# A change to a kernel

A Trainium2 kernel in Tile. Each change is traced through the code before it is run; then its result is given, and at the end why.

## The inputs

From the reference program:

~~~python
D_MODEL = 2048
BATCH = 1
SEQ = 256
DEPTH = 1
HEAD_DIM = 128
MIX_WIDTH = D_MODEL
N_HEADS_TOTAL = MIX_WIDTH // HEAD_DIM
N_HEADS_SB = N_HEADS_TOTAL // 2
N_HEADS_DIL = N_HEADS_TOTAL - N_HEADS_SB
SB_WIDTH = N_HEADS_SB * HEAD_DIM
DIL_WIDTH = N_HEADS_DIL * HEAD_DIM
IN_WIDTH = 3 * (SB_WIDTH + DIL_WIDTH)
IN_SPLITS = (SB_WIDTH, 2 * SB_WIDTH, 3 * SB_WIDTH, 3 * SB_WIDTH + DIL_WIDTH, 3 * SB_WIDTH + 2 * DIL_WIDTH)
D_FF = -(-8 * D_MODEL // (3 * 256)) * 256
PLI_DIM = 256
BLOCK = 128
DIL_GROUPS = ((128, 1), (512, 4), (2048, 16))
NUM_BUCKETS = 32
MAX_DISTANCE = 2048
RMS_EPS = 1e-6
kernel_name = "hybrid_stickbreak_dilated_sandwich_trunk"
_first_inputs = setup_inputs
_narrow_inputs = setup_inputs
_drawn_inputs = setup_inputs
def setup_inputs(seed: int = 0) -> dict:
    key = jax.random.key(seed)
    ks = jax.random.split(key, 15)
    def normal(k, shape, scale):
        return jax.random.normal(k, shape, jnp.float32) * scale
    def gain(k, shape):
        return 1.0 + normal(k, shape, 0.01)
    return {
        "x": normal(ks[0], (BATCH, SEQ, D_MODEL), 1.0),
        "p": normal(ks[1], (DEPTH, BATCH, SEQ, PLI_DIM), 1.0),
        "ln_mix_pre": gain(ks[2], (DEPTH, D_MODEL)),
        "w_in": normal(ks[3], (DEPTH, D_MODEL, IN_WIDTH), D_MODEL ** -0.5),
        "ln_head": gain(ks[4], (DEPTH, MIX_WIDTH)),
        "w_out": normal(ks[5], (DEPTH, MIX_WIDTH, D_MODEL), MIX_WIDTH ** -0.5),
        "ln_mix_post": gain(ks[6], (DEPTH, D_MODEL)),
        "rel_bias": normal(ks[7], (NUM_BUCKETS, N_HEADS_DIL), 0.5),
        "ln_ffn_pre": gain(ks[8], (DEPTH, D_MODEL)),
        "w_gate_up": normal(ks[9], (DEPTH, D_MODEL, 2 * D_FF), D_MODEL ** -0.5),
        "w_down": normal(ks[10], (DEPTH, D_FF, D_MODEL), D_FF ** -0.5),
        "ln_ffn_post": gain(ks[11], (DEPTH, D_MODEL)),
        "ln_pli": gain(ks[12], (DEPTH, D_MODEL)),
        "w_pli_gate": normal(ks[13], (DEPTH, D_MODEL, D_MODEL), D_MODEL ** -0.5),
        "w_pli_proj": normal(ks[14], (DEPTH, PLI_DIM, D_MODEL), PLI_DIM ** -0.5),
    }
def setup_inputs(seed=0):
    import zlib
    import numpy as np
    out = dict(_first_inputs(seed))
    spreads = {}
    factors = {'ln_mix_pre': 4.869,
     'ln_head': 7.251,
     'ln_mix_post': 6.985,
     'ln_ffn_pre': 7.126,
     'ln_ffn_post': 8.0,
     'ln_pli': 8.0}
    for name, (base, spread) in spreads.items():
        noise = np.random.default_rng([zlib.crc32(name.encode()), seed]).standard_normal(out[name].shape)
        drawn = base * np.exp(spread * noise) if base else spread * noise
        out[name] = jnp.asarray(drawn.astype(out[name].dtype))
    for name, factor in factors.items():
        out[name] = (out[name] * factor).astype(out[name].dtype)
    return out
def setup_inputs(seed=0):
    out = dict(_narrow_inputs(seed))
    wider = {'ln_head': 5.19,
     'ln_mix_post': 5.03,
     'ln_ffn_pre': 6.04,
     'ln_ffn_post': 8.74,
     'ln_pli': 12.0}
    for name, times in wider.items():
        mean = out[name].mean()
        out[name] = (mean + times * (out[name] - mean)).astype(out[name].dtype)
    return out
def setup_inputs(seed=0):
    import zlib
    import numpy as np
    out = dict(_drawn_inputs(seed))
    spreads = {}
    factors = {}
    for name, (base, spread) in spreads.items():
        noise = np.random.default_rng([zlib.crc32(name.encode()), seed]).standard_normal(out[name].shape)
        drawn = base * np.exp(spread * noise) if base else spread * noise
        out[name] = jnp.asarray(drawn.astype(out[name].dtype))
    for name, factor in factors.items():
        out[name] = (out[name] * factor).astype(out[name].dtype)
    return out
~~~

## The kernel

This version passes the check below.

~~~python
import math
from collections import deque
from contextlib import ExitStack, nullcontext
import concourse.bass as bass
import concourse.tile as tile
from concourse import mybir
from concourse.masks import make_identity
from concourse._compat import with_exitstack
F32 = mybir.dt.float32
BF16 = mybir.dt.bfloat16
F32R = mybir.dt.float32r
AF = mybir.ActivationFunctionType
ALU = mybir.AluOpType
P = 128
T = 2
D = 2048
KC = D // P
NB = 512
HD = 128
NH = 8
DFF = 5632
EPS = 1e-6
BIG = 1e30
KG = 2
WEIGHT_AHEAD = 200
CHAIN_AHEAD = 1000
TAIL = 2
FRONT = 2
@with_exitstack
def kernel_body(
    ctx: ExitStack,
    tc: tile.TileContext,
    x: bass.AP,
    p: bass.AP,
    ln_mix_pre: bass.AP,
    w_in: bass.AP,
    ln_head: bass.AP,
    w_out: bass.AP,
    ln_mix_post: bass.AP,
    rel_bias: bass.AP,
    ln_ffn_pre: bass.AP,
    w_gate_up: bass.AP,
    w_down: bass.AP,
    ln_ffn_post: bass.AP,
    ln_pli: bass.AP,
    w_pli_gate: bass.AP,
    w_pli_proj: bass.AP,
    xT: bass.AP,
    pT: bass.AP,
    gains: bass.AP,
    onehot: bass.AP,
    addc: bass.AP,
    out: bass.AP,
):
    nc = tc.nc
    x, p, w_in, w_out = x[0], p[0, 0], w_in[0], w_out[0]
    w_gate_up, w_down, w_pli_gate, w_pli_proj = w_gate_up[0], w_down[0], w_pli_gate[0], w_pli_proj[0]
    out = out[0]
    const = ctx.enter_context(tc.tile_pool(name="const", bufs=1))
    wp = ctx.enter_context(tc.tile_pool(name="wp", bufs=4))
    small = ctx.enter_context(tc.tile_pool(name="small", bufs=4))
    dram = ctx.enter_context(tc.tile_pool(name="dram", bufs=1, space=bass.MemoryType.DRAM))
    ps_m = ctx.enter_context(tc.tile_pool(name="ps_m", bufs=4, space=bass.MemoryType.PSUM))
    ps_t = ctx.enter_context(tc.tile_pool(name="ps_t", bufs=2, space=bass.MemoryType.PSUM))
    ps_a = ctx.enter_context(tc.tile_pool(name="ps_a", bufs=2, space=bass.MemoryType.PSUM))
    hT_hi = const.tile([P, KC, T, P], F32R, name="hT_hi")
    hT_lo = const.tile([P, KC, T, P], F32R, name="hT_lo")
    y_sb = const.tile([P, T, D], F32, name="y_sb")
    gpost = const.tile([P, D], F32, name="gpost")
    junk = const.tile([P, NB], BF16, name="junk")
    ident = const.tile([P, P], F32, name="ident")
    gT = const.tile([P, 64], F32, name="gT")
    pT_hi = const.tile([P, 2, T, P], F32R, name="pT_hi")
    pT_lo = const.tile([P, 2, T, P], F32R, name="pT_lo")
    x_v = x.rearrange("(t q) d -> q t d", q=P)
    out_v = out.rearrange("(t q) d -> q t d", q=P)
    def load_w(src, k0, n0, parts=1, gain=None):
        with tc.high_priority(offset=WEIGHT_AHEAD):
            raw = wp.tile([P, KG, NB], F32, name="wraw", bufs=4)
            hi = wp.tile([P, KG, NB], F32R, name="whi", bufs=5)
            lo = wp.tile([P, KG, NB], F32R, name="wlo", bufs=5)
            kp = KG // parts
            for i in range(parts):
                sl = slice(i * kp, (i + 1) * kp)
                k1 = (k0 + i * kp) * P
                nc.sync.dma_start(
                    out=raw[:, sl], in_=src[k1:k1 + kp * P, n0:n0 + NB].rearrange("(c q) n -> q c n", q=P))
            for i in range(parts):
                sl = slice(i * kp, (i + 1) * kp)
                if gain is None:
                    nc.scalar.copy(hi[:, sl], raw[:, sl])
                    nc.vector.tensor_tensor(lo[:, sl], raw[:, sl], hi[:, sl].bitcast(F32), ALU.subtract)
                    continue
                for c in range(i * kp, (i + 1) * kp):
                    g = gT[:, gain + k0 + c:gain + k0 + c + 1]
                    nc.scalar.activation(out=hi[:, c], in_=raw[:, c], func=AF.Copy, scale=g)
                    nc.vector.scalar_tensor_tensor(
                        out=lo[:, c], in0=raw[:, c], scalar=g, in1=hi[:, c].bitcast(F32),
                        op0=ALU.mult, op1=ALU.subtract)
        return hi, lo
    pending = deque()
    clock = [0]
    def tick(n=1):
        for _ in range(n):
            clock[0] += 1
            if pending and pending[0][1]():
                pending.popleft()[0]()
    def later(fn, ready=lambda: True, first=False):
        (pending.appendleft if first else pending.append)((fn, ready))
    def after(n):
        at = clock[0] + n
        return lambda: clock[0] >= at
    class Chunk:
        def __init__(self, aT, src, k0, nk, n0, gain=None):
            self.gain = gain
            self.aT, self.src, self.k0, self.nk, self.n0 = aT, src, k0, nk, n0
            self.pm = [ps_m.tile([P, NB], F32, name="pm") for _ in range(T)]
            self.w = {}
        def load(self, g, parts=1):
            self.w[g] = load_w(self.src, self.k0 + g * KG, self.n0, parts, self.gain)
        def mm(self, t, g):
            a_hi, a_lo = self.aT
            hi, lo = self.w[g]
            for c in range(KG):
                for a, b in ((a_hi, hi), (a_hi, lo), (a_lo, hi)):
                    nc.tensor.matmul(
                        self.pm[t], lhsT=a[:, g * KG + c, t, :], rhs=b[:, c, :],
                        start=g == 0 and c == 0 and a is a_hi and b is hi,
                        stop=g * KG + c == self.nk - 1 and a is a_lo)
        def step(self, g, parts=1):
            self.load(g, parts)
            for t in range(T):
                self.mm(t, g)
            tick()
    def gemm(aT, src, k0, nk, n0, evac, front=0, tail=0, before=None, gain=None):
        c = Chunk(aT, src, k0, nk, n0, gain)
        ng = nk // KG
        for g in range(front):
            c.load(g)
        for t in range(T):
            for g in range(front):
                c.mm(t, g)
        for g in range(front, ng - tail):
            parts = before(g) if before else None
            c.step(g, parts or 1)
        for g in range(ng - tail, ng):
            c.load(g)
        for t in range(T):
            for g in range(ng - tail, ng):
                c.mm(t, g)
            with tc.high_priority(offset=CHAIN_AHEAD) if tail else nullcontext():
                evac(t, c.pm[t])
    nc.scalar.dma_start(out=gT, in_=gains)
    nc.scalar.preload_act_table_set("natural_log_exp_and_others")
    nc.vector.memset(junk, 0.0)
    warm = ps_m.tile([P, NB], F32, name="pm")
    for _ in range(10):
        nc.tensor.matmul(warm, lhsT=junk[:, 0:P], rhs=junk, start=True, stop=True)
    make_identity(nc, ident)
    G_PRE, G_HEAD, G_FFN, G_PLI = 0, 16, 32, 48
    mhalf = const.tile([P, T], F32, name="mhalf")
    nc.gpsimd.memset(mhalf, -0.5)
    def sum_squares():
        ss = small.tile([P, 5], F32, name="ss")
        nc.vector.memset(ss[:, 4:5], EPS)
        return ss
    def rsqrt(ss, n):
        r = small.tile([P, n], F32, name=f"rs{n}")
        nc.gpsimd.tensor_tensor(r, ss, mhalf[:, 0:n], ALU.pow)
        return r
    def token_rs(x_sb, t):
        ss = sum_squares()
        for c in range(4):
            nc.scalar.activation(
                out=junk, in_=x_sb[:, t, c * NB:(c + 1) * NB], func=AF.Square,
                scale=1.0 / math.sqrt(D), accum_out=ss[:, c:c + 1])
        s1 = small.tile([P, 1], F32, name="s1")
        nc.vector.tensor_reduce(s1, ss, axis=mybir.AxisListType.X, op=ALU.add)
        return rsqrt(s1, 1)
    def split_T(x_sb, t, c):
        pt = ps_t.tile([P, NB], F32, name="pt")
        for k in range(4):
            nc.tensor.transpose(
                out=pt[:, k * P:(k + 1) * P], in_=x_sb[:, t, (c * 4 + k) * P:(c * 4 + k + 1) * P], identity=ident)
        ptv = pt.rearrange("q (k m) -> q k m", m=P)
        ks = slice(c * 4, (c + 1) * 4)
        nc.scalar.copy(hT_hi[:, ks, t, :], ptv)
        nc.vector.tensor_tensor(hT_lo[:, ks, t, :], ptv, hT_hi[:, ks, t, :].bitcast(F32), ALU.subtract)
    def post_norm(x_sb, t, ssy):
        s1 = small.tile([P, 1], F32, name="s1")
        nc.vector.tensor_reduce(s1, ssy, axis=mybir.AxisListType.X, op=ALU.add)
        r = rsqrt(s1, 1)
        for c in range(4):
            sl = slice(c * NB, (c + 1) * NB)
            nc.vector.scalar_tensor_tensor(
                out=x_sb[:, t, sl], in0=y_sb[:, t, sl], scalar=r, in1=x_sb[:, t, sl], op0=ALU.mult, op1=ALU.add)
            split_T(x_sb, t, c)
    hT = (hT_hi, hT_lo)
    with tc.tile_pool(name="mixed", bufs=1) as mixed:
        oT_hi = mixed.tile([P, KC, T, P], F32R, name="oT_hi")
        oT_lo = mixed.tile([P, KC, T, P], F32R, name="oT_lo")
        attn = ExitStack()
        mix = attn.enter_context(tc.tile_pool(name="mix", bufs=1, side="right"))
        mix2 = attn.enter_context(tc.tile_pool(name="mix2", bufs=2, side="right"))
        tmp = attn.enter_context(tc.tile_pool(name="tmp", bufs=7, side="right"))
        bias = mix.tile([P, NH, 2 * P], F32, name="bias")
        rs, rsq = [], []
        xT_sb = y_sb.rearrange("q t (k m) -> q (t k) m", m=T * P)
        def load_x(g):
            with tc.high_priority(offset=WEIGHT_AHEAD):
                ks = slice(g * KG, (g + 1) * KG)
                nc.sync.dma_start(out=xT_sb[:, ks], in_=xT[:, ks])
                for kk in range(ks.start, ks.stop):
                    g_col = gT[:, G_PRE + kk:G_PRE + kk + 1]
                    h_hi = hT_hi[:, kk].rearrange("q t m -> q (t m)")
                    nc.scalar.activation(out=h_hi, in_=xT_sb[:, kk], func=AF.Copy, scale=g_col)
                    nc.vector.scalar_tensor_tensor(
                        out=hT_lo[:, kk].rearrange("q t m -> q (t m)"), in0=xT_sb[:, kk], scalar=g_col,
                        in1=h_hi.bitcast(F32), op0=ALU.mult, op1=ALU.subtract)
            return 2 if g < 2 else 1
        late = []
        def load_norm(g):
            if 1 <= g <= 4:
                sl = slice((g - 1) * NB, g * NB)
                with tc.high_priority(offset=WEIGHT_AHEAD):
                    nc.sync.dma_start(out=y_sb[:, :, sl], in_=x_v[:, :, sl])
            if g == 4:
                for t in range(T):
                    r = token_rs(y_sb, t)
                    rq = small.tile([P, 1], F32, name="rsq")
                    nc.vector.tensor_scalar(rq, r, 1.0 / math.sqrt(HD), None, ALU.mult)
                    rs.append(r)
                    rsq.append(rq)
                for evac, t, pm in late:
                    evac(t, pm)
        zmask = mix.tile([P, 3, P], BF16, name="zmask")
        nc.vector.memset(zmask, 0.0)
        for j in (0, 2):
            nc.gpsimd.affine_select(
                out=zmask[:, j, :], in_=zmask[:, j, :], pattern=[[1, P]], base=-1, channel_multiplier=-1,
                compare_op=ALU.is_ge, fill=-BIG)
        ntri = mix.tile([P, P], F32R, name="ntri")
        nones = mix.tile([P, P], F32R, name="nones")
        tri = tmp.tile([P, 3 * P], F32, name="tmp")
        nc.vector.memset(tri[:, 0:P], -1.0)
        nc.vector.tensor_copy(nones, tri[:, 0:P])
        nc.gpsimd.affine_select(
            out=tri[:, 0:P], in_=tri[:, 0:P], pattern=[[-1, P]], base=-1, channel_multiplier=1,
            compare_op=ALU.is_ge, fill=0.0)
        nc.vector.tensor_copy(ntri, tri[:, 0:P])
        mark = [None]
        def project_T(n0, scale, name, before=None):
            box = []
            def evac(t, pm):
                nat = mix2.tile([P, NB], F32, name="nat")
                mark[0] = nc.scalar.activation(out=nat, in_=pm, func=AF.Copy, scale=scale[t]).ins
                def transpose():
                    pt = ps_t.tile([P, NB], F32, name="pt")
                    for h in range(4):
                        nc.tensor.transpose(
                            out=pt[:, h * P:(h + 1) * P], in_=nat[:, h * P:(h + 1) * P], identity=ident)
                    if not box:
                        box.append(mix.tile([P, 2, 4, T, P], F32R, name=name))
                    hi, lo = box[0][:, 0, :, t, :], box[0][:, 1, :, t, :]
                    ptv = pt.rearrange("q (h m) -> q h m", m=P)
                    nc.scalar.copy(hi, ptv)
                    nc.vector.tensor_tensor(lo, ptv, hi.bitcast(F32), ALU.subtract)
                later(transpose, after(2), first=True)
            gemm(hT, w_in, 0, KC, n0, lambda t, pm: evac(t, pm) if rs else late.append((evac, t, pm)),
                 before=before)
            return box
        def project_v(n0):
            box = []
            def evac(t, pm):
                if not box:
                    box.append(mix.tile([P, T, 4, HD], F32, name="v"))
                nc.scalar.activation(
                    out=box[0][:, t].rearrange("q h e -> q (h e)"), in_=pm, func=AF.Copy, scale=rs[t])
            gemm(hT, w_in, 0, KC, n0, evac)
            return box[0]
        def product(out, a, b):
            for i, (u, w) in enumerate(((0, 0), (0, 1), (1, 0))):
                nc.tensor.matmul(out, lhsT=a[u], rhs=b[w], start=i == 0, stop=i == 2)
        def parts(box, h, ts):
            x = box[0]
            if len(ts) == 2:
                return [x[:, i, h].rearrange("q t m -> q (t m)") for i in range(2)]
            return [x[:, i, h, ts[0]] for i in range(2)]
        def values(aT, v, h):
            po = ps_a.tile([P, NB], F32, name="pa")
            nc.tensor.matmul(po[:, 0:P], lhsT=aT[:, 0:P], rhs=v[:, 0, h, :], start=True, stop=True)
            nc.tensor.matmul(po[:, P:2 * P], lhsT=aT[:, P:2 * P], rhs=v[:, 0, h, :], start=True, stop=False)
            nc.tensor.matmul(po[:, P:2 * P], lhsT=aT[:, 2 * P:3 * P], rhs=v[:, 1, h, :], start=False, stop=True)
            return po
        def head_out(po, head, den):
            ss = small.tile([P, T], F32, name="ssh")
            for t in range(T):
                nc.scalar.activation(
                    out=junk[:, 0:P], in_=po[:, t * P:(t + 1) * P], func=AF.Square,
                    scale=1.0 / math.sqrt(HD), accum_out=ss[:, t:t + 1])
            if den is None:
                d2 = small.tile([P, T], F32, name="d2")
                nc.vector.tensor_scalar(d2, ss, EPS, None, ALU.add)
            else:
                d2 = small.tile([P, T], F32, name="d2")
                nc.vector.scalar_tensor_tensor(out=d2, in0=den, scalar=EPS, in1=den, op0=ALU.mult, op1=ALU.mult)
                nc.vector.tensor_tensor(d2, d2, ss, ALU.add)
            r = rsqrt(d2, T)
            o = tmp.tile([P, 3 * P], F32, name="tmp")
            for t in range(T):
                nc.vector.tensor_scalar(
                    o[:, t * P:(t + 1) * P], po[:, t * P:(t + 1) * P], r[:, t:t + 1], None, ALU.mult)
            def finish():
                pt = ps_t.tile([P, NB], F32, name="pt")
                for t in range(T):
                    nc.tensor.transpose(out=pt[:, t * P:(t + 1) * P], in_=o[:, t * P:(t + 1) * P], identity=ident)
                g = gT[:, G_HEAD + head:G_HEAD + head + 1]
                ptv = pt[:, 0:2 * P].rearrange("q (t m) -> q t m", m=P)
                nc.scalar.activation(out=oT_hi[:, head], in_=ptv, func=AF.Copy, scale=g)
                nc.vector.scalar_tensor_tensor(
                    out=oT_lo[:, head], in0=ptv, scalar=g, in1=oT_hi[:, head].bitcast(F32),
                    op0=ALU.mult, op1=ALU.subtract)
            return finish
        def stick_head(q, k, vbox, h, head):
            st = {}
            def logits():
                z = ps_a.tile([P, NB], F32, name="pa")
                product(z[:, 0:2 * P], parts(k, h, [0]), parts(q, h, [0, 1]))
                product(z[:, 2 * P:3 * P], parts(k, h, [1]), parts(q, h, [1]))
                zm = st["zm"] = tmp.tile([P, 3 * P], F32, name="tmp")
                nc.vector.tensor_tensor(zm, z[:, 0:3 * P], zmask.rearrange("q j m -> q (j m)"), ALU.add)
                e = tmp.tile([P, 3 * P], F32, name="tmp")
                nc.vector.scalar_tensor_tensor(out=e, in0=zm, scalar=-1.0, in1=zm, op0=ALU.mult, op1=ALU.min)
                nc.scalar.activation(out=e, in_=e, func=AF.Exp)
                nc.scalar.activation(out=e, in_=e, func=AF.Ln, bias=1.0)
                sp = tmp.tile([P, 3 * P], F32, name="tmp")
                nc.vector.scalar_tensor_tensor(out=sp, in0=zm, scalar=0.0, in1=e, op0=ALU.max, op1=ALU.add)
                sps = st["sp"] = mix2.tile([P, 2, 3 * P], F32R, name="sps", bufs=4)
                nc.scalar.copy(sps[:, 0], sp)
                nc.vector.tensor_tensor(sps[:, 1], sp, sps[:, 0].bitcast(F32), ALU.subtract)
                nc.vector.scalar_tensor_tensor(out=zm, in0=zm, scalar=0.0, in1=e, op0=ALU.min, op1=ALU.subtract)
            def sums():
                zm, sp = st["zm"], st["sp"]
                la = ps_a.tile([P, NB], F32, name="pa")
                for i in range(2):
                    nc.tensor.matmul(la[:, 0:3 * P], lhsT=ntri, rhs=sp[:, i], start=i == 0, stop=False)
                for i in range(2):
                    nc.tensor.matmul(la[:, P:2 * P], lhsT=nones, rhs=sp[:, i, 2 * P:3 * P], start=False, stop=i == 1)
                nc.vector.tensor_tensor(zm, zm, la[:, 0:3 * P], ALU.add)
                nc.scalar.activation(out=zm, in_=zm, func=AF.Exp)
            def out():
                st["f"] = head_out(values(st["zm"], vbox[0], h), head, None)
            return [logits, sums, out, lambda: st["f"]()]
        def dilated_head(q, k, vbox, h, head):
            st = {}
            def logits():
                z = ps_a.tile([P, NB], F32, name="pa")
                product(z[:, 0:P], parts(q, h, [0]), parts(k, h, [0]))
                product(z[:, P:3 * P], parts(q, h, [1]), parts(k, h, [0, 1]))
                lm = st["lm"] = tmp.tile([P, 3 * P], F32, name="tmp")
                m = small.tile([P, T], F32, name="m")
                den = st["den"] = small.tile([P, T], F32, name="den")
                nm = small.tile([P, T], F32, name="nm")
                b = bias[:, head - NH, :]
                for t, sl, bs in ((0, slice(0, P), b[:, P:2 * P]), (1, slice(P, 3 * P), b)):
                    nc.vector.tensor_tensor_reduce(
                        out=lm[:, sl], in0=z[:, sl], in1=bs, op0=ALU.add, op1=ALU.max,
                        scale=1.0, scalar=-3.0e38, accum_out=m[:, t:t + 1])
                nc.vector.tensor_scalar(nm, m, -1.0, None, ALU.mult)
                for t, sl in ((0, slice(0, P)), (1, slice(P, 3 * P))):
                    nc.scalar.activation(
                        out=lm[:, sl], in_=lm[:, sl], func=AF.Exp, bias=nm[:, t:t + 1], accum_out=den[:, t:t + 1])
            def turn():
                lm = st["lm"]
                pt = ps_t.tile([P, NB], F32, name="pt")
                for j in range(3):
                    nc.tensor.transpose(out=pt[:, j * P:(j + 1) * P], in_=lm[:, j * P:(j + 1) * P], identity=ident)
                aT = st["aT"] = tmp.tile([P, 3 * P], F32, name="tmp")
                nc.vector.tensor_copy(aT, pt[:, 0:3 * P])
            def out():
                st["f"] = head_out(values(st["aT"], vbox[0], h), head, st["den"])
            return [logits, turn, out, lambda: st["f"]()]
        def load_bias():
            oh = tmp.tile([P, 3 * P], F32, name="tmp")
            ac = tmp.tile([P, 3 * P], F32, name="tmp")
            line = tmp.tile([P, 3 * P], F32, name="tmp")
            rb = small.tile([32, NH], F32, name="rb", bufs=1)
            with tc.issue_after(mark[0]):
                nc.scalar.dma_start(out=oh[0:32], in_=onehot)
                nc.scalar.dma_start(out=rb, in_=rel_bias)
                nc.scalar.dma_start(out=ac[0:NH], in_=addc)
            with tc.issue_after(mark[0]):
                nc.scalar.dma_start(out=gpost, in_=ln_mix_post.broadcast_to([P, D]))
                pT_sb = mix2.tile([P, NB], F32, name="nat")
                nc.scalar.dma_start(out=pT_sb.rearrange("q (k m) -> q k m", k=2), in_=pT)
            def lines():
                pl = ps_a.tile([P, NB], F32, name="pa")
                nc.tensor.matmul(pl[0:NH, 0:384], lhsT=rb, rhs=oh[0:32], start=True, stop=True)
                nc.vector.tensor_tensor(line[0:NH], pl[0:NH, 0:384], ac[0:NH], ALU.add)
                scratch = dram.tile([NH, P, 384], F32, name="scratch")
                nc.gpsimd.dma_start(out=scratch, in_=line[0:NH].unsqueeze(1).broadcast_to([NH, P, 384]))
                skew = bass.AP(tensor=scratch.tensor, offset=scratch.offset + 127, ap=[[383, P], [P * 384, NH], [1, 2 * P]])
                nc.gpsimd.dma_start(out=bias, in_=skew)
                nc.scalar.copy(pT_hi.rearrange("q k t m -> q (k t m)"), pT_sb)
                nc.vector.tensor_tensor(
                    pT_lo.rearrange("q k t m -> q (k t m)"), pT_sb,
                    pT_hi.rearrange("q k t m -> q (k t m)").bitcast(F32), ALU.subtract)
            later(lines, after(4), first=True)
        W = NH * HD
        for base, attend in ((0, stick_head), (3 * W, dilated_head)):
            for grp in range(2):
                n0 = base + grp * NB
                first = n0 == 0
                k = project_T(n0 + W, rs, "kT", before=load_x if first else None)
                if grp and not base:
                    load_bias()
                q = project_T(n0, rsq, "qT", before=load_norm if first else None)
                vbox = []
                hs = [attend(q, k, vbox, h, (0 if base == 0 else NH) + grp * 4 + h) for h in range(4)]
                for h, i in [(h, i) for i in range(4) for h in range(4)]:
                    later(hs[h][i], (lambda vbox=vbox: bool(vbox)) if i >= 2 else (lambda: True))
                vbox.append(project_v(n0 + 2 * W))
        ssy = [sum_squares() for _ in range(T)]
        x_sb = None
        def evac_out(n, last):
            def evac(t, pm):
                nc.scalar.activation(
                    out=junk, in_=pm, func=AF.Square, scale=1.0 / math.sqrt(D), accum_out=ssy[t][:, n:n + 1])
                sl = slice(n * NB, (n + 1) * NB)
                nc.vector.tensor_tensor(y_sb[:, t, sl], pm, gpost[:, sl], ALU.mult)
                if last:
                    post_norm(x_sb, t, ssy[t])
            return evac
        oT = (oT_hi, oT_lo)
        pair = [Chunk(oT, w_out, 0, KC, n * NB) for n in range(2)]
        ng = KC // KG
        for gs in (range(0, ng - 2), range(ng - 2, ng)):
            for n in range(2):
                for g in gs:
                    pair[n].step(g)
                    if g < ng - 2:
                        tick()
            if gs.start == 0:
                while pending:
                    tick()
                attn.close()
        for n in range(2):
            for t in range(T):
                evac_out(n, False)(t, pair[n].pm[t])
        x_sb = ctx.enter_context(tc.tile_pool(name="xs", bufs=1, side="right")).tile([P, T, D], F32, name="x_sb")
        for c in range(4):
            sl = slice(c * NB, (c + 1) * NB)
            nc.sync.dma_start(out=x_sb[:, :, sl], in_=x_v[:, :, sl])
        for n in range(2, 4):
            gemm(oT, w_out, 0, KC, n * NB, evac_out(n, n == 3), tail=TAIL if n == 3 else 0)
    with tc.tile_pool(name="ffn", bufs=1) as ffn, tc.tile_pool(name="ffn2", bufs=4) as ffn2:
        pp = ffn.tile([P, T, D], F32, name="pp")
        def embed(ns):
            for n in ns:
                def evac(t, pm):
                    nc.scalar.copy(pp[:, t, n * NB:(n + 1) * NB], pm)
                gemm((pT_hi, pT_lo), w_pli_proj, 0, 2, n * NB, evac)
        embed(range(2))
        rs = [token_rs(x_sb, t) for t in range(T)]
        nc.gpsimd.dma_start(out=gpost, in_=ln_ffn_post.broadcast_to([P, D]))
        fT_hi = ffn.tile([P, 24, T, P], F32R, name="fT_hi")
        fT_lo = ffn.tile([P, 24, T, P], F32R, name="fT_lo")
        ssy = [sum_squares() for _ in range(T)]
        for j0, j1 in ((0, 6), (6, 11)):
            for j in range(j0, j1):
                s = [None, None]
                def evac_g(t, pm):
                    s[t] = ffn2.tile([P, NB], F32, name="silu")
                    nc.scalar.activation(out=s[t], in_=pm, func=AF.Silu, scale=rs[t])
                def evac_u(t, pm):
                    nc.vector.scalar_tensor_tensor(
                        out=s[t], in0=pm, scalar=rs[t], in1=s[t], op0=ALU.mult, op1=ALU.mult)
                    pt = ps_t.tile([P, NB], F32, name="pt")
                    for k in range(4):
                        nc.tensor.transpose(
                            out=pt[:, k * P:(k + 1) * P], in_=s[t][:, k * P:(k + 1) * P], identity=ident)
                    ptv = pt.rearrange("q (k m) -> q k m", m=P)
                    ks = slice((j - j0) * 4, (j - j0 + 1) * 4)
                    nc.scalar.copy(fT_hi[:, ks, t, :], ptv)
                    nc.vector.tensor_tensor(fT_lo[:, ks, t, :], ptv, fT_hi[:, ks, t, :].bitcast(F32), ALU.subtract)
                gemm(hT, w_gate_up, 0, KC, j * NB, evac_g, front=FRONT if j == 0 else 0, gain=G_FFN)
                gemm(hT, w_gate_up, 0, KC, DFF + j * NB, evac_u, gain=G_FFN)
            def evac_down(n, part):
                def evac(t, pm):
                    sl = slice(n * NB, (n + 1) * NB)
                    if part == 0:
                        nc.scalar.copy(y_sb[:, t, sl], pm)
                        return
                    nc.vector.tensor_tensor(y_sb[:, t, sl], y_sb[:, t, sl], pm, ALU.add)
                    nc.scalar.activation(
                        out=junk, in_=y_sb[:, t, sl], func=AF.Square, scale=1.0 / math.sqrt(D),
                        accum_out=ssy[t][:, n:n + 1])
                    nc.vector.tensor_tensor(y_sb[:, t, sl], y_sb[:, t, sl], gpost[:, sl], ALU.mult)
                    if n == 3:
                        post_norm(x_sb, t, ssy[t])
                return evac
            part = 0 if j0 == 0 else 1
            for n in range(4):
                gemm((fT_hi, fT_lo), w_down, j0 * 4, (j1 - j0) * 4, n * NB, evac_down(n, part),
                     tail=TAIL if part == 1 and n == 3 else 0)
        embed(range(2, 4))
        rs = [token_rs(x_sb, t) for t in range(T)]
        def evac_gate(n):
            def evac(t, pm):
                pieces = 2 if n == 3 and t == 1 else 1
                w = NB // pieces
                for i in range(pieces):
                    cols = slice(i * w, (i + 1) * w)
                    sl = slice(n * NB + i * w, n * NB + (i + 1) * w)
                    g = ffn2.tile([P, NB], F32, name="silu")
                    nc.scalar.activation(out=g[:, cols], in_=pm[:, cols], func=AF.Sigmoid, scale=rs[t])
                    nc.vector.tensor_tensor(g[:, cols], g[:, cols], pp[:, t, sl], ALU.mult)
                    nc.vector.tensor_tensor(g[:, cols], g[:, cols], x_sb[:, t, sl], ALU.add)
                    nc.sync.dma_start(out=out_v[:, t, sl], in_=g[:, cols])
            return evac
        for n in range(4):
            gemm(hT, w_pli_gate, 0, KC, n * NB, evac_gate(n), gain=G_PLI,
                 front=FRONT if n == 0 else 0, tail=TAIL if n == 3 else 0)
_INS = ['x', 'p', 'ln_mix_pre', 'w_in', 'ln_head', 'w_out', 'ln_mix_post', 'rel_bias',
        'ln_ffn_pre', 'w_gate_up', 'w_down', 'ln_ffn_post', 'ln_pli', 'w_pli_gate', 'w_pli_proj']
_OUTS = [((1, 256, 2048), 'float32')]
def _distance_constants():
    import numpy as np
    onehot = np.zeros((32, 384), np.float32)
    addc = np.full((8, 384), -BIG, np.float32)
    for i in range(384):
        d = 255 - i
        if d < 0:
            continue
        b = d if d < 16 else min(31, 16 + int(np.float32(np.log(np.float32(d) / np.float32(16)))
                                              / np.float32(math.log(128)) * np.float32(16)))
        onehot[b, i] = 1.0
        c = sum(1 for w, r in ((128, 1), (512, 4), (2048, 16)) if d <= w and d % r == 0)
        if c:
            addc[:, i] = np.float32(math.log(c))
    return {"onehot": onehot, "addc": addc}
def _layouts(inputs):
    import numpy as np
    def cols(a):
        a = np.asarray(a)
        return np.ascontiguousarray(a.reshape(a.shape[0], -1, P).transpose(2, 1, 0))
    gains = np.concatenate([cols(inputs[n])[:, :, 0] for n in ("ln_mix_pre", "ln_head", "ln_ffn_pre", "ln_pli")], 1)
    return {"xT": cols(inputs["x"][0]), "pT": cols(inputs["p"][0, 0]), "gains": gains, **_distance_constants()}
def kernel(**inputs):
    import numpy as _np
    import concourse.bacc as _bacc
    import concourse.tile as _tile
    from concourse import mybir as _mybir
    from concourse.bass_utils import run_bass_kernel_spmd as _run
    nc = _bacc.Bacc("TRN2", target_bir_lowering=False, num_devices=1)
    arrays, args = {}, []
    for name, a in [(n, inputs[n]) for n in _INS] + list(_layouts(inputs).items()):
        a = _np.ascontiguousarray(a)
        arrays[f"in_{name}_dram"] = a
        args.append(nc.dram_tensor(f"in_{name}_dram", a.shape, _mybir.dt.from_np(a.dtype), kind="ExternalInput").ap())
    for i, (shape, dtype) in enumerate(_OUTS):
        dt = _mybir.dt.from_np(_np.dtype(dtype))
        args.append(nc.dram_tensor(f"out_{i}_dram", shape, dt, kind="ExternalOutput").ap())
    with _tile.TileContext(nc) as tc:
        kernel_body(tc, *args)
    r = _run(nc, [arrays], core_ids=[0])
    got = tuple(r.results[0][f"out_{i}_dram"] for i in range(len(_OUTS)))
    return got[0]
~~~

## The check

Each version is built for the chip and then run in the instruction-level simulator with its race detector on. The run must end, and the outputs must be finite and agree with the reference within bounds. A version can fail by a data race, a semaphore race, a deadlock, NaN or inf, wrong values, a read of memory that it has not written, or a refusal by the build. The simulator fills memory that was never written with NaN and refuses most reads of bytes that still belong to an earlier tile. Tile gives a tile its slot at its first write; tiles of one tag take their slots in the order in which the code first writes them, while other ready work may be reordered; a deadlock over slots is found when the kernel is built.

## Change 1, to the kernel above

~~~diff
--- before.py
+++ after.py
@@ -389,10 +389,6 @@
                 nc.scalar.dma_start(out=oh[0:32], in_=onehot)
                 nc.scalar.dma_start(out=rb, in_=rel_bias)
                 nc.scalar.dma_start(out=ac[0:NH], in_=addc)
-            with tc.issue_after(mark[0]):
-                nc.scalar.dma_start(out=gpost, in_=ln_mix_post.broadcast_to([P, D]))
-                pT_sb = mix2.tile([P, NB], F32, name="nat")
-                nc.scalar.dma_start(out=pT_sb.rearrange("q (k m) -> q k m", k=2), in_=pT)
             def lines():
                 pl = ps_a.tile([P, NB], F32, name="pa")
                 nc.tensor.matmul(pl[0:NH, 0:384], lhsT=rb, rhs=oh[0:32], start=True, stop=True)
@@ -401,11 +397,18 @@
                 nc.gpsimd.dma_start(out=scratch, in_=line[0:NH].unsqueeze(1).broadcast_to([NH, P, 384]))
                 skew = bass.AP(tensor=scratch.tensor, offset=scratch.offset + 127, ap=[[383, P], [P * 384, NH], [1, 2 * P]])
                 nc.gpsimd.dma_start(out=bias, in_=skew)
+            later(lines, after(4), first=True)
+        def load_late():
+            pT_sb = y_sb[:, 0, 0:NB]
+            with tc.high_priority(offset=WEIGHT_AHEAD):
+                nc.sync.dma_start(out=gpost, in_=ln_mix_post.broadcast_to([P, D]))
+                nc.sync.dma_start(out=pT_sb.rearrange("q (k m) -> q k m", k=2), in_=pT)
+            def split():
                 nc.scalar.copy(pT_hi.rearrange("q k t m -> q (k t m)"), pT_sb)
                 nc.vector.tensor_tensor(
                     pT_lo.rearrange("q k t m -> q (k t m)"), pT_sb,
                     pT_hi.rearrange("q k t m -> q (k t m)").bitcast(F32), ALU.subtract)
-            later(lines, after(4), first=True)
+            later(split, after(8), first=True)
         W = NH * HD
         for base, attend in ((0, stick_head), (3 * W, dilated_head)):
             for grp in range(2):
@@ -414,6 +417,8 @@
                 k = project_T(n0 + W, rs, "kT", before=load_x if first else None)
                 if grp and not base:
                     load_bias()
+                if grp and base:
+                    load_late()
                 q = project_T(n0, rsq, "qT", before=load_norm if first else None)
                 vbox = []
                 hs = [attend(q, k, vbox, h, (0 if base == 0 else NH) + grp * 4 + h) for h in range(4)]
~~~

### Trace

1. The diff, hunk by hunk.
- Hunk 1 removes from `load_bias` the ACT-queue loads of `gpost` and of `pT_sb`, a tile of tag `nat` (pool `mix2`, `bufs=2`).
- Hunk 2 ends `lines` after the `bias` load, still queued `after(4), first=True`. It adds `load_late`: SP loads into `gpost` and `y_sb[:, 0, 0:NB]`, and a deferred `split` that fills `pT_hi`/`pT_lo`, queued `after(8), first=True`.
- Hunk 3 calls `load_late()` when `grp and base`, that is in group 1 of the dilated heads, between the k and q projections.

2. Hunk 1: what did the removed lines order? `gpost` is read first in `evac_out`, and `pT_hi`/`pT_lo` in `embed`. Both come after the attention loops, so moving their writers to the last group still places them first in the code. Tile tracks these dependencies and generates the semaphores. The `nat` tag now has only the two tiles per `project_T`, one fewer in group 1 of the first half. `mark[0]` remains in use for `oh`, `rb` and `ac`.

3. Hunk 2, operands: `y_sb[:, 0, 0:NB]` is [128, 512] F32, and the rearrange gives [128, 2, 256]. `pT` comes from `cols(p)`, shape [128, 2, 256]. Shapes match. The DMAs go to SBUF, F32 to F32, on SP. `nc.scalar.copy` writes F32R from an SBUF view, and the subtract has two SBUF inputs starting at partition 0. No legality question stays open.

4. Is `y_sb[:, 0, 0:NB]` live at that time? It held `xT_sb` for `load_x`, then `x_v` pieces from `load_norm`, last read by `token_rs` in the first group's q projection. The next writer is `evac_out(0, False)`, after the `while pending: tick()` drain, so `split` is traced before that write. The RAW and WAR edges on `y_sb` then fall in the right order. This place closes.

5. Hunk 2, the queue. `tick` looks only at `pending[0]`: `if pending and pending[0][1](): pending.popleft()[0]()`. An unready head blocks everything behind it. `split` goes to the front with readiness at clock + 8. What stands behind it at that moment?

6. The k projection of the last group: `gemm(hT, w_in, 0, KC, n0, ...)` has KC=16, KG=2, so `ng` is 8, with front=tail=0. There are 8 `c.step` calls and 8 ticks. Let the clock be C afterwards. Then `evac(0)` and `evac(1)` run, each making a `nat` tile, written by `nc.scalar.activation(out=nat, ...)`. Each does `later(transpose, after(2), first=True)`. The queue becomes [tk1, tk0, leftovers], with tk1 and tk0 ready at C+2. `load_late` then makes it [split, tk1, tk0, leftovers], with `split` ready at C+8.

7. Leftovers: the dilated group 0 queued 16 stages. Of its 8 `project_v` ticks the first finds tq1 unready, the next two pop tq1 and tq0, and five pop stages, leaving 11. The k projection of group 1 pops 8, leaving 3. All four `logits` of that group have already been traced.

8. The q projection: 8 steps, ticks C+1 to C+8. At C+1 through C+7 `split` is not ready and nothing pops. At C+8 the test `clock[0] >= at` holds and `split` pops. The gemm's ticks are then used up, with tk1 and tk0 still queued. Only now do q's `evac(0)` and `evac(1)` trace their `nat` writes and put tq0, then tq1, at the front: [tq1, tq0, tk1, tk0, leftovers].

9. Compare the existing delay of 4 in `load_bias`: ticks 1 to 3 nothing, tick 4 `lines`, ticks 5 and 6 tk1 and tk0, all within q's eight ticks. There k's `nat` tiles are read before q's are written in the code. In the very first group, the late evacuations run in `load_norm(4)`, and ticks remain for both transposes before q's evacuation. So the eight-tick delay is the first case where q's evacuation precedes k's transposes.

10. Is that a slot problem? `nat` has `bufs=2`. Order of first writes: natk0, natk1, natq0, natq1. natk0 and natk1 fill both slots. Their last readers are tk0 and tk1, so a slot for natq0 exists only after at least one of those transposes has run, although both are traced later.

11. Can the scheduler save this by moving tk ahead of natq0's write? tk1 reads natk1, already written, and `ident`. But it also writes `pt = ps_t.tile([P, NB], F32, name="pt")`, a tag whose tiles are first written in code order. The code's order, from project_v's ticks, is: C+9 nothing (tq1 ready at C+10), C+10 tq1, C+11 tq0, C+12 tk1, C+13 tk0. So tk1's `pt` cannot be first written before those of tq1 and tq0, whatever the number of free PSUM slots.

12. The cycle: tk1's first write of `pt` waits for the first `pt` write of tq1. That write is the transpose reading natq1. natq1's write comes after natq0's in its tag, and natq0 waits for the release of a k `nat`. That release waits for tk1 or tk0. tk0 stands behind tq1's `pt` in the same order, so neither release can come first. No schedule that keeps tag order breaks the cycle.

13. Could another tag's accesses release `nat` some other way? Each `nat` tile has only its `activation` as writer and its four transposes as readers, all in the one `transpose` closure. Nothing else frees it.

14. Hunk 3 and the values otherwise: `kT` is first written by tk1 and read by the group's `logits`, which were appended behind tk0. They look up `box[0]` only when run, so no missing box arises while tracing. `qT` is the same. Tracing finishes without a Python error, and the fault is left to the scheduling.

15. Weighing. `y_sb` reuse, `gpost` and `pT` shapes, and later readers all hold. The delay of 8 equals the whole tick count of the q projection, so k's transposes are traced behind q's, while the two-slot `nat` tag and the ordered `pt` tag each wait for the other. This is certain on every schedule and met when the slots are assigned at build. Forecast: a deadlock over slots.

Verdict before the run: it deadlocks (chance of passing: 4 in 100).

### Result

The version deadlocked.

~~~text
DeadlockException: Deadlock detected!
Tile ss_3599 (needed by I-3600, InstMemset from kernel.py::165) is waiting for a slot of tag 'ss' (without tag= or offset=, a tile's tag is its name) of pool 'small' (bufs=4); all of that tag's slots are held by ss_2669, ss_2671, ss_3576, ss_3586.
Tile nat_2471 (needed by I-2472, InstActivation from kernel.py::256) is waiting for a slot of tag 'nat' (without tag= or offset=, a tile's tag is its name) of pool 'mix2' (bufs=2); all of that tag's slots are held by nat_2317, nat_2319.
Tile whi_3008 (needed by I-3011, InstTensorCopy from kernel.py::91) is waiting for a slot of tag 'whi' (without tag= or offset=, a tile's tag is its name) of pool 'wp' (bufs=5); all of that tag's slots are held by whi_2838, whi_2886, whi_2934, whi_2962, whi_2990.
Tile pm_2675 (needed by I-2939, InstMatmult from kernel.py::126) is waiting for a slot of tag 'pm' (without tag= or offset=, a tile's tag is its name) of pool 'ps_m' (bufs=4); all of that tag's slots are held by pm_2323, pm_2324, pm_2673, pm_2674.
Tile wraw_3082 (needed by I-3085, InstDMACopy from kernel.py::86) is waiting for a slot of tag 'wraw' (without tag= or offset=, a tile's tag is its name) of pool 'wp' (bufs=4); all of that tag's slots are held by wraw_3007, wraw_3025, wraw_3043, wraw_3064.
If the tiles on a line above must be live at the same time, raise bufs= for their tag or give some of them another tag.
  line 569, in kernel: with _tile.TileContext(nc) as tc:
~~~

## Trying a fix

Steps 8 to 12 found this fault. `nat_2471`, written at line 256, is the q projection's first `nat`; `nat_2317` and `nat_2319` are the k pair, whose transposes `split` held back. Likely the `pm`, `whi`, `wraw` and `ss` lines only follow from it. The transposes must not stand behind `split`.

~~~diff
--- before.py
+++ after.py
@@ -409,5 +409,5 @@
                     pT_lo.rearrange("q k t m -> q (k t m)"), pT_sb,
                     pT_hi.rearrange("q k t m -> q (k t m)").bitcast(F32), ALU.subtract)
-            later(split, after(8), first=True)
+            later(split, after(8))
         W = NH * HD
         for base, attend in ((0, stick_head), (3 * W, dilated_head)):
~~~

With `split` at the back, tk1 and tk0 pop at C+2 and C+3, before q's evacuations, and the three leftovers at C+4 to C+6. `split` pops at C+8, ahead of the last group's stages and well before `evac_out` rewrites `y_sb`. It is alone in the queue by then and delays no other job, so the other stages keep the passing kernel's order. The remaining risk is a hidden fault in reusing `y_sb` or in the moved loads; the tracked dependencies make that small. Chance of passing: 94 in 100.

The patched version passed the check.

The run confirms that taking `first=True` off `split` removes the deadlock; the patched version was not run on a chip. It cures the fault and gives up only the place at the head, since `after(8)` and the moved loads stay. "The transposes must not stand behind `split`" is too strict: behind a front job they are safe if enough ticks remain, as with `later(lines, after(4), first=True)`. The run did not test hunks alone.

## Why change 1 failed

The rule: a tag's tiles are first written in code order, and a slot comes free only after its tile's last use, for these `nat` tiles the last reader. With `nat` at two slots, both k transposes therefore have to be traced before q's evacuations, because afterwards their `pt` tiles come behind those of q's transposes. Before the change nothing stood ahead of them in the last group's q projection, and `after(4)` on `lines` left ticks 5 and 6 for them in the earlier one.

On a chip. The build stops while the instructions are being ordered, so no program exists and nothing reaches a chip.

The trace in hindsight. Steps 6 to 8 decided it: they put `split` ahead of k's transposes and count the eight ticks that this uses up. Steps 10 to 12 supply the two-slot `nat` tag and the `pt` order that close the cycle. The message confirms the `nat` wait with both slots held. It has no 'pt' line, which fits the trace: that order is not a shortage of slots, and it rests on the stated rule. The `y_sb` reuse closed in step 4 is kept by the patched version, which passed.

To carry over. When a deferred job is put at the head of a queue whose head blocks the rest, count the ticks until it is ready, plus one for each job behind it up to the last one that must free a slot, against the ticks before the next writes to that slot's tag.
